# A change to a kernel

A Trainium2 kernel in raw Bass. Each change is traced through the code before it is run; then its result is given, and at the end why.

## The inputs

From the reference program:

~~~python
D_MODEL = 2048
BATCH = 1
SEQ = 256
DEPTH = 1
CHUNK = 64
CONV_WIDTH = D_MODEL
CONV_K = 3
SSM_WIDTH = D_MODEL // 2
SSM_GROUP = 16
SSM_GROUPS = SSM_WIDTH // SSM_GROUP
SSM_STATE = 64
DT_MIN = 0.001
DT_MAX = 0.1
RMS_EPS = 1e-6
_SIZES = (CONV_WIDTH, CONV_WIDTH, CONV_WIDTH, CONV_WIDTH,
          SSM_WIDTH, SSM_WIDTH,
          D_MODEL, D_MODEL)
N_IN = int(sum(_SIZES))
SPLITS = tuple(int(s) for s in np.cumsum(_SIZES)[:-1])
HEAD_DIM = 64
ATTN_WIDTH = D_MODEL // 2
RWKV_WIDTH = D_MODEL - ATTN_WIDTH
N_ATTN_HEADS = ATTN_WIDTH // HEAD_DIM
N_RWKV_HEADS = RWKV_WIDTH // HEAD_DIM
DILATED_PATTERNS = ((128, 1), (512, 4), (2048, 16))
REL_BUCKETS = 32
REL_MAX_DIST = 2048
RWKV_DECAY_RANK = max(32, int(round(1.8 * RWKV_WIDTH ** 0.5 / 32)) * 32)
RWKV_A_RANK = max(32, int(round(1.8 * RWKV_WIDTH ** 0.5 / 32)) * 32)
RWKV_GATE_RANK = max(32, int(round(0.6 * RWKV_WIDTH ** 0.8 / 32)) * 32)
IN_COLS = 3 * ATTN_WIDTH + RWKV_COLS
GN_EPS = 64e-5
def setup_inputs(seed=0):
    out = dict(first_inputs(seed))
    for name, value in second_inputs(seed + 1).items():
        if name != "x":
            out[name + "_2"] = value
    return out
def setup_inputs(seed=0):
    import zlib
    import numpy as np
    out = dict(_drawn_inputs(seed))
    spreads = {}
    factors = {'norm_g': 4.303,
     'a_re': 64.0,
     'a_im': 64.0,
     'log_dt': 64.0,
     'b_re': 64.0,
     'b_im': 64.0,
     'c_re': 64.0,
     'c_im': 64.0,
     'b_glu': 64.0,
     'rwkv_w_up_2': 2.884,
     'rwkv_a0_2': 3.196,
     'rwkv_k_k_2': 28.604,
     'rwkv_ln_w_2': 2.88,
     'rwkv_ln_b_2': 7.432}
    for name, (base, spread) in spreads.items():
        noise = np.random.default_rng([zlib.crc32(name.encode()), seed]).standard_normal(out[name].shape)
        drawn = base * np.exp(spread * noise) if base else spread * noise
        out[name] = __import__('jax').numpy.asarray(drawn.astype(out[name].dtype))
    for name, factor in factors.items():
        out[name] = (out[name] * factor).astype(out[name].dtype)
    return out
~~~

## The kernel

This version passes the check below. Parts that the changes do not touch are left out, as marked.

~~~python
import math
from contextlib import ExitStack
import numpy as np
import concourse.bass as bass
from concourse import mybir
F32 = mybir.dt.float32
F32R = mybir.dt.float32r
BF16 = mybir.dt.bfloat16
ALU = mybir.AluOpType
ACT = mybir.ActivationFunctionType
AX = mybir.AxisListType
P = 128
L = 256
# ... lines 14 to 49 left out
PCOLS = {}
# ... lines 51 to 60 left out
for _n, _w in [("iota", 256), ("inchunk", 256), ("ones", 128), ("hones", 128), ("ident", 128), ("maskg", 128),
# ... lines 62 to 93 left out
def hybrid_kernel(nc, wmain, wdown, bst_dram, cst_dram, par_dram, const_dram, x_dram, lora_dram,
                  gup_dram, bias_dram, out_dram):
    ctx = ExitStack()
    with ctx:
        base = -(-nc.sbuf_base // 64) * 64
        ctx.enter_context(nc.sbuf_tensor("arena", [P, nc.sbuf_usable_end // 4 - base // 4 - 32], F32))
# ... lines 100 to 102 left out
        def sem(name):
            return ctx.enter_context(nc.semaphore(name))
# ... lines 105 to 199 left out
        aux = ctx.enter_context(nc.psum_tensor("ps_aux", [P, 4, 512], F32))
# ... lines 201 to 205 left out
        def cst(name):
            c, w = CCOLS[name]
            return const[:, c:c + w]
        zero_b, mask_b = cst("zero").bitcast(BF16), cst("inchunk").bitcast(BF16)
        w_loaded = [sem(f"w_loaded{s}") for s in range(RING)]
        hi_ready, lo_ready, unit_used = sem("hi_ready"), sem("lo_ready"), sem("unit_used")
# ... lines 212 to 253 left out
        qk_free, bonus_out = [sem("qk_free0"), sem("qk_free1")], sem("bonus_out")
# ... lines 255 to 257 left out
        def hrow(h):
            return slice(64 * h, 64 * h + 64)
# ... lines 260 to 264 left out
        def bu_at(t):
            return aux[:, (0, 1, 3, 2)[t], :].rearrange("p (a n) -> p a n", a=2)
# ... lines 267 to 275 left out
        A, B, C = [aux[:, 0], aux[:, 1]], [aux[:, 2], aux[:, 3]], [main[:, 2], main[:, 3]]
        OUT = {"n2": A, "n2t": C, "vt": B, "n4": A, "n4t": C, "w2": B, "n8": A, "w4": C, "bkt": B, "w8": A, "x": C,
               "qt": B, "q": A, "md": C, "q2": B, "g1": C, "mt": A, "n": C, "sa": B, "y": A}
        G0, G2, S = aux[:, 0:2, :], aux[:, 2:4, :], aux[:, 2, :]
# ... lines 280 to 316 left out
        def _(pool):
            link = Links(pool, pool_link)
            pool.sem_inc(h_ready, GO)
            def scan_b(i):
                src = bst_dram[0] if isinstance(i, int) else bst_dram[bass.ds(i, 1)].rearrange("a p n -> p (a n)")
                pool.dma_start(bstage[:, :, :].rearrange("p a n -> p (a n)"), src).then_inc(b_loaded, 16)
            def scan_c(i):
                src = cp[:, 0, :, :, :].rearrange("p a b c -> p (a b c)") if isinstance(i, int) else (
                    cp[:, bass.ds(i, 1), :, :, :].rearrange("p z a b c -> p (z a b c)"))
                nc.gpsimd.tensor_copy(cstage[:, :, :, :].rearrange("p a b c -> p (a b c)"), src).then_inc(c_staged, 1)
# ... lines 327 to 377 left out
            def load_bias(s, src):
                pool.dma_start(biasb[:, s, :, :].rearrange("p h n -> p (h n)"), src).then_inc(bias_loaded[s], 16)
            def add_count(i, s):
                pool.wait_ge(bias_loaded[s], i * 16 + 16)
                nc.gpsimd.tensor_tensor(biasb[:, s, :, :], biasb[:, s, :, :],
                                        cst("lncount").unsqueeze(1).to_broadcast([P, 2, 384]), ALU.add)\
# ... lines 384 to 398 left out
        def _(act):
# ... lines 400 to 438 left out
            def drain(func, out, src, g):
                return nc.scalar.activation(out, src, func).then_inc(bank_free[g.c % 4], 1)
# ... lines 441 to 445 left out
            for b in range(8):
# ... lines 447 to 451 left out
                if b == 3:
                    act.wait_ge(ssq_ready, 1)
                    nc.scalar.activation(tmp[:, 0, :], aux[:, 3, 0:L], ACT.Sqrt, bias=eps0, scale=1.0 / D).then_inc(root_ready, 1)
# ... lines 455 to 462 left out
            def scan_parameters(b):
# ... lines 464 to 468 left out
                if b == 2:
# ... lines 470 to 474 left out
                    nc.scalar.activation(sv["cos"][:, :], sv["abs"][:, :], ACT.Sin, scale=-SIN_SCALE,
                                         bias=cst("halfpi")).then_inc(s_act, 1)
# ... lines 477 to 485 left out
            def angles(i):
                c, _ = CCOLS["iota"]
# ... lines 488 to 491 left out
            def trig(i):
# ... lines 493 to 496 left out
                nc.scalar.activation(cosi[:, :, :], cosi[:, :, :], ACT.Sin, scale=-SIN_SCALE,
                                     bias=cst("halfpi")).then_inc(trig_ready, 1)
# ... lines 499 to 582 left out
            def root(src, dst, scale, eps="eps"):
                nc.scalar.activation(dst, src, ACT.Sqrt, bias=cst(eps), scale=scale).then_inc(norm_root, 1)
            n0 = UNIT0["lora"]
            for b in range(3):
                split_hi(At(n0 + 2 * b + 3))
                split_hi(At(n0 + 2 * b + 4))
                if b == 0:
                    act.wait_ge(ms_ready, 1)
                    nc.scalar.activation(tmp[:, 0, :], tmp[:, 1, :], ACT.Sqrt).then_inc(norm_root, 1)
                    root(aux[:, 3, 0:L], sq[:, 1, :], 1.0 / D)
# ... lines 593 to 600 left out
            for b in range(24):
                split_hi(At(n0 + 2 * b + 3))
                split_hi(At(n0 + 2 * b + 4))
                if b < 8:
                    act.wait_ge(up_mm, b + 1)
                    nc.scalar.activation(sw[:, b, :], aux[:, b % 2, 0:L], ACT.Sigmoid, bias=par_c("w0", b))
                    nc.scalar.activation(aa[:, b, :], aux[:, 2 + b % 2, 0:L], ACT.Sigmoid, bias=par_c("a0", b))\
# ... lines 608 to 639 left out
            def aux_all(lo_, hi_):
                return aux[:, lo_:hi_, :].rearrange("p b n -> p (b n)").rearrange("p (j n) -> p j n", n=L)
# ... lines 642 to 648 left out
            def values(p):
# ... lines 650 to 652 left out
                nc.scalar.activation(vt[:, :, :].rearrange("p b n -> p (b n)"), aux[:, 2 + p % 2, L:2 * L], ACT.Copy)\
                    .then_inc(vt_sb, 1)
            def probs(p):
# ... lines 656 to 658 left out
                for h in range(2):
                    ins = nc.scalar.activation(pt[:, h, :], aux[:, h, 0:384], ACT.Copy)
# ... lines 661 to 694 left out
            def variance(i):
                act.wait_ge(gn_mm, 2 * i + 2)
                nc.scalar.activation(grt[:, :, :].rearrange("p j n -> p (j n)"), aux[:, 2, :], ACT.Copy).then_inc(gn_var, 1)
            def group_root(i, src):
                nc.scalar.activation(grt[:, :, :].rearrange("p j n -> p (j n)"), src, ACT.Ln, bias=cst("gneps"),
# ... lines 700 to 710 left out
            def core(i, last):
                def copy(name, dst):
                    act.wait_ge(core_mm, i * len(MM) + MM[name] + GO)
                    for h in range(2):
                        ins = nc.scalar.activation(dst[hrow(h), :, :].rearrange("p j n -> p (j n)"),
                                                   OUT[name][h][hrow(h), :], ACT.Copy)
# ... lines 717 to 722 left out
                for h in range(2):
                    ins = nc.scalar.activation(st[hrow(1 - h), :, h, :], OUT["vt"][h][hrow(1 - h), :]
# ... lines 725 to 753 left out
                for h in range(1 if last else 2):
                    ins = nc.scalar.activation(vr[hrow(h), :, toks(i)], OUT["y"][h][hrow(h), :]
# ... lines 756 to 761 left out
            nc.scalar.activation(gg[:, 0:1], cst("eps"), ACT.Ln)
            act.wait_ge(gn_mm, 2 * NCH)
            group_root(NCH - 1, aux[:, 2, :])
# ... lines 765 to 779 left out
            def ffn(i):
                for b in range(4):
                    split_hi(At(n0 + 2 * b + 3, 8, i))
                    split_hi(At(n0 + 2 * b + 4, 8, i))
                    if b == 0 and i is None:
                        act.wait_ge(norm_sum, 2)
                        root(aux[:, 3, 0:L], tmp[:, 0, :], 1.0 / D)
# ... lines 787 to 808 left out
            root(aux[:, 3, 0:L], tmp[:, 0, :], 1.0 / D)
        @block.vector
        def _(dve):
# ... lines 812 to 968 left out
            def conv(i, i0=0, last=False):
                for p, kind in enumerate(KINDS):
# ... lines 971 to 974 left out
                    if p == SCAN_Y:
                        dve.wait_ge(h_used, k * TPB + TPB + GO)
                        V.scalar_tensor_tensor(blk(ug, k), blk(ug, k), par_c("d_skip", k), aux[:, 2, 0:L], ALU.mult, ALU.add)\
# ... lines 978 to 1044 left out
            c1, _ = PCOLS["final_g"]
            c2, _ = PCOLS["norm1"]
            link(V.tensor_tensor(gg[:, :], par[:, c1:c1 + KB], par[:, c2:c2 + KB], ALU.mult))
# ... lines 1048 to 1073 left out
            for b in range(3):
                lead(At(n0 + 2 * b))
                if b == 0:
                    dve.wait_ge(norm_sum, 1)
                    link(V.tensor_scalar(tmp[:, 1, :], aux[:, 3, 0:L], EPS / D, EPS * EPS, ALU.mult, ALU.add))
                    V.scalar_tensor_tensor(tmp[:, 1, :], aux[:, 3, L:2 * L], 1.0 / D, tmp[:, 1, :], ALU.mult, ALU.add)\
# ... lines 1080 to 1099 left out
            for b in range(24):
# ... lines 1101 to 1117 left out
                if b == 12:
                    dve.wait_ge(head_mm, 1)
                    for c in range(4):
                        ins = V.tensor_scalar(rs[:, 2 * c:2 * c + 2, :].rearrange("p j n -> p (j n)"), aux[:, c, :], 1e-24, None,
# ... lines 1122 to 1146 left out
            def stage(i):
                t = tokens(i)
                for h in range(2):
                    V.tensor_copy(bkc[hrow(h), :, h, :], bb[hrow(h), :, t])
                    ins = V.tensor_copy(bkc[hrow(h), :, 1 - h, :], kr[hrow(h), :, t])
# ... lines 1152 to 1174 left out
            def outputs(p):
                dve.wait_ge(o_mm, p + 1)
                o = aux[:, 2 + p % 2, 0:L]
# ... lines 1178 to 1180 left out
            for b in range(24):
# ... lines 1182 to 1186 left out
                V.tensor_tensor(qkv[:, 3 * (s % 2) + c, :], main[:, b % 2, 0:L], rstd[:, :], ALU.mult).then_inc(qk_free[b % 2], 1)
                if b in (0, 1):
                    dve.wait_ge(head_mm, 2)
                    for c2 in range(2 * b, 2 * b + 2):
                        ins = V.tensor_tensor(sw[:, 2 * c2:2 * c2 + 2, :].rearrange("p j n -> p (j n)"), aux[:, c2, :],
# ... lines 1192 to 1200 left out
            def mask(name, h):
                c, w = CCOLS[name]
                return const[hrow(h), c:c + w].unsqueeze(1).to_broadcast([64, 8, w])
            def flat(t, h):
                return t[hrow(h), :, :].rearrange("p j n -> p (j n)")
            def heads(bank_, h):
                return bank_[h][hrow(h), :].rearrange("p (j n) -> p j n", n=CH)
# ... lines 1208 to 1213 left out
            def diagonal_and_rest(banks, which=(0, 1)):
                for h in which:
                    V.tensor_tensor(mat["n"][hrow(h), :, :], heads(banks, h), mask("mdiag", h), ALU.mult)
                    V.tensor_tensor(mat["f"][hrow(h), :, :], heads(banks, h), mask("moff", h), ALU.mult)
                    ins = V.tensor_tensor(mat["nt"][hrow(h), :, :], ga[hrow(h), h, :, :], mask("mdiagt", h), ALU.mult)
# ... lines 1219 to 1241 left out
            def centre(i):
                dve.wait_ge(gn_mm, 2 * i + 1)
                t = vr[:, :, tokens(i)]
                V.scalar_tensor_tensor(t, aux[:, 3, :].rearrange("p (j n) -> p j n", n=CH), -1.0 / 64, t, ALU.mult, ALU.add)\
# ... lines 1246 to 1269 left out
            def chunk(i, last=False):
# ... lines 1271 to 1275 left out
                def take(name, dst):
                    mm(name)
                    for h in range(2):
                        ins = V.tensor_copy(flat(dst, h), OUT[name][h][hrow(h), :])
                    done(name, ins)
                def plus(name, dst, old):
                    mm(name)
                    for h in range(2):
                        ins = V.tensor_tensor(flat(dst, h), flat(old, h), OUT[name][h][hrow(h), :], ALU.add)
# ... lines 1285 to 1294 left out
                for h in range(2):
                    V.memset(st[hrow(h), :, h, :], 0.0)
# ... lines 1297 to 1321 left out
                for h in range(2):
                    ins = V.tensor_copy(st[hrow(h), :, h, :], heads(OUT["sa"], h))
# ... lines 1324 to 1332 left out
                if last:
# ... lines 1334 to 1336 left out
                    V.tensor_copy(vr[hrow(1), :, tokens(i)], heads(OUT["y"], 1)).then_inc(y_half, 1)
# ... lines 1338 to 1372 left out
            x3_sum(KB - 1, KB - 1)
            V.memset(tmp[:, 1, 0:1], 0.0).then_inc(acc_ready, 1)
            n0, g0 = UNIT0["ffn"], BLOCK0["ffn"]
            def ffn(i):
                for b in range(4):
                    step(At(n0, 8, i), b)
                    g = At(g0 + b, 4, i)
                    if b == 0 and i is None:
                        dve.wait_ge(norm_root, 3)
                        V.reciprocal(rstd[:, :], tmp[:, 0, :]).then_inc(rstd_ready, 1)
                        dve.wait_ge(rstd_ready, 3)
                    if b % 2 == 0:
                        to_gate(g, At(b // 2, 2, i))
                    else:
                        k = At(b // 2, 2, i)
                        evac(V.tensor_tensor(tmp[:, 0, :], bank(g), rstd[:, :], ALU.mult), g)
                        dve.wait_ge(bank_free[g.c % 4], g.turns(4, 1))
                        dve.wait_ge(gate_out, k.v(1))
                        j = b // 2 if i is None else i * 2 + b // 2
                        link(V.tensor_tensor(f[:, b // 2, :], tmp[:, 0, :], gt[:, b // 2, :], ALU.mult))
                        split_value(f[:, b // 2, :], blk(ah, j), blk(al, j), act_ready)
            ffn(None)
            with dve.Fori(1, FB // 2) as i:
                link.loop(i, 4, 1)
                ffn(i)
            link.done(FB // 2 - 1)
            link(V.memset(acc[:, 0, :], 0.0))
            n0, g0 = UNIT0["down"], BLOCK0["down"]
            def down(i, c=0, last=False):
                for b in range(4):
                    for u in range(6):
                        if not (last and 6 * b + u + 3 >= 24):
                            split_lo(At(n0 + 24 * c + 6 * b + u + 3, 24, i), down_width((u + 3) % 6))
                    dve.wait_ge(unit_used, At(n0 + 24 * c + 6 * b + 6, 24, i).v())
                    g = At(g0 + 4 * c + b, 4, i)
                    j = c * 4 + b if i is None else i * 4 + b
                    xj = blk(x, j)
                    V.tensor_tensor(xj, xj, bank(g), ALU.add).then_inc(res_ready, 1)
                    dve.wait_ge(res_ready, j + (KB + 1))
                    dve.wait_ge(sq_ready, j + (2 * KB + 1))
                    if last and b == 3:
                        break
                    evac(V.tensor_tensor(acc[:, 0, :], acc[:, 0, :], sq[:, 0, :], ALU.add), g)
                    dve.wait_ge(bank_free[g.c % 4], g.turns(4, 1))
                    if last and b == 2:
                        V.memset(tmp[:, 1, 0:1], 0.0).then_inc(acc_ready, 1)
            with dve.Fori(0, 3) as i:
                down(i)
            down(None, 3, True)
            dve.wait_ge(norm_root, 4)
            link(V.reciprocal(rstd[:, :], tmp[:, 0, :]))
            dve.wait_ge(x_scaled, 1)
            for j0, j1 in OUT_PIECES:
                V.tensor_tensor(x[:, j0:j1, :], x[:, j0:j1, :], rstd[:, :].unsqueeze(1).to_broadcast([P, j1 - j0, L]), ALU.mult)\
                    .then_inc(out_ready, 1)
        @block.tensor
        def _(pe):
            for counted in (h_used, vt_mm, core_mm):
                pe.sem_inc(counted, GO)
            def unit(n, out, xs_, kb0, kbs, first, last, split=None):
                s = n.c % RING
                high, low = xs_ if isinstance(xs_, tuple) else (xs_[:, 0, :, :], xs_[:, 1, :, :])
                pe.wait_ge(lo_ready, n.v(1))
                for kk in range(kbs):
                    w = slice(kk * P, (kk + 1) * P)
                    k = kb0 + kk
                    if split and k % (split[2:] or (1,))[0] == 0:
                        pe.wait_ge(split[0], split[1] + k // (split[2:] or (1,))[0] + 1)
                    nc.tensor.matmul(out, whi[:, s, w], high[:, k, :], start=(first and kk == 0), stop=False)
                    nc.tensor.matmul(out, whi[:, s, w], low[:, k, :], start=False, stop=False)
                    ins = nc.tensor.matmul(out, wlo[:, s, w], high[:, k, :], start=False, stop=(last and kk == kbs - 1))
                ins.then_inc(unit_used, 1)
            def bank(g):
                return main[:, g.c % 4, 0:L]
            def free(g):
                if g.i is not None or g.c >= 4:
                    pe.wait_ge(bank_free[g.c % 4], g.turns(4))
            def whole(n, out, xs_, split=None):
                unit(n, out, xs_, 0, 8, True, False, split)
                unit(n + 1, out, xs_, 8, 8, False, True, split)
# ... lines 1453 to 1458 stand in the diff
                s = half
                pe.wait_ge(lo_ready, half + 1)
                for k in range(8 * half, 8 * half + 8):
                    w = slice((k - 8 * half) * P, (k - 8 * half + 1) * P)
                    if k % 4 == 0:
                        pe.wait_ge(raw_ready, k // 4 + 1)
                    nc.tensor.matmul(bank(At(g0)), whi[:, s, w], rawh[:, k, :], start=(k == 0), stop=False)
                    nc.tensor.matmul(bank(At(g0)), whi[:, s, w], rawl[:, k, :], start=False, stop=False)
                    ins = nc.tensor.matmul(bank(At(g0)), wlo[:, s, w], rawh[:, k, :], start=False, stop=(k == KB - 1))
                ins.then_inc(unit_used, 1)
            for b in range(1, 8):
                column(At(n0 + 2 * b), At(g0 + b), (rawh, rawl))
                if b == 2:
                    pe.wait_ge(ones_ready, 1)
                    pe.wait_ge(xsq_summed, 1)
                    for k in range(2):
                        ins = nc.tensor.matmul(aux[:, 3, 0:L], ones0, xsq[0][:, k, :], start=(k == 0), stop=(k == 1))
                    ins.then_inc(ssq_ready, 1)
            pe.wait_ge(xs_ready, len(PIECES))
            n0, g0 = UNIT0["zb"], BLOCK0["zb"]
            for b in range(8):
                column(At(n0 + 2 * b), At(g0 + b), xs)
            def scan_bu(i):
                pe.wait_ge(b_loaded, i * 16 + 16)
                pe.wait_ge(u_staged, i + 1)
                pe.wait_ge(bu_used, i * TPB + GO)
                pe.wait_ge(y_used, i + GO)
                for part in range(2):
                    for t in range(TPB):
                        rows = slice(32 * t, 32 * t + 32)
                        ins = nc.tensor.matmul(bu_at(t)[:, part, :], bstage[rows, part, :], ustage[rows, :],
                                               start=True, stop=True, tile_position=(32 * t, 0))
                        if part == 1:
                            ins.then_inc(bu_ready, 1)
            def scan_y(i):
                pe.wait_ge(c_staged, i + 1)
                pe.wait_ge(bu_used, i * TPB + TPB + GO)
                pe.wait_ge(h_ready, i * TPB + TPB + GO)
                for part in range(2):
                    for t in range(TPB):
                        ins = nc.tensor.matmul(aux[32 * t:32 * t + 32, 2, 0:L], cstage[:, t, part, :],
                                               hs[t // 2][:, t % 2, part, :],
                                               start=(part == 0), stop=(part == 1), tile_position=(0, 32 * t))
                        if part == 1:
                            ins.then_inc(h_used, 1)
            n0, g0 = UNIT0["conv"], BLOCK0["conv"]
            with pe.Fori(0, SB) as i:
                for p, kind in enumerate(KINDS):
                    if p == SCAN_BU:
                        scan_bu(i)
                    if p == SCAN_Y:
                        scan_y(i)
                    n = At(n0 + 2 * p, 20, i)
                    if kind == "cg":
                        pe.wait_ge(ga_copied, i * 2 + p // 5 + GO)
                    if kind == "ga":
                        g = At(g0 + conv_bank(p) - 2, 8, i)
                        pe.wait_ge(bank_free[g.c % 4], g.turns(4, 1))
                        whole(n, bank(g), xs)
# ... lines 1518 to 1523 stand in the diff
                        pe.wait_ge(ga_copied, KB + GO)
                    column(At(n0 + 2 * b, 8, i), At(g0 + b, 4, i), xs)
            n0, g0 = UNIT0["outa"], BLOCK0["outa"]
            pe.wait_ge(ya_ready, KB + 2)
            with pe.Fori(0, 4) as i:
                for b in range(4):
                    column(At(n0 + 2 * b, 8, i), At(g0 + b, 4, i), yas)
            n0, g0 = UNIT0["glu"], BLOCK0["glu"]
            for b in range(8):
                free(At(g0 + b))
                unit(At(n0 + b), bank(At(g0 + b)), ybs, 0, 8, True, True, (yb_ready, 0, 2) if b == 0 else None)
            n0, g0 = UNIT0["outb"], BLOCK0["outb"]
            with pe.Fori(0, 4) as i:
                for b in range(4):
                    free(At(g0 + b, 4, i))
                    unit(At(n0 + b, 4, i), bank(At(g0 + b, 4, i)), yos, 0, 8, True, True, (yo_ready, 0) if b == 0 else None)
            n0, g0 = UNIT0["wo"], BLOCK0["wo"]
            with pe.Fori(0, 4) as i:
                for b in range(4):
                    column(At(n0 + 2 * b, 8, i), At(g0 + b, 4, i), ms, (m_ready, 0) if b == 0 else None)
            def norm_total(n, w):
                pe.wait_ge(acc_ready, n - 1)
                nc.tensor.matmul(aux[:, 3, 0:w], cst("ones"), acc[:, :, :].rearrange("p a n -> p (a n)")[:, 0:w],
                                 start=True, stop=True).then_inc(norm_sum, 1)
            n0, g0 = UNIT0["lora"], BLOCK0["lora"]
            for b in range(3):
                g = At(g0 + b)
                free(g)
                unit(At(n0 + 2 * b), bank(g), ns, 0, 8, True, False, (in_ready, 0) if b == 0 else None)
                if b == 0:
                    norm_total(2, 2 * L)
                unit(At(n0 + 2 * b + 1), bank(g), ns, 8, 8, False, True, (in_ready, 0) if b == 0 else None)
            n0, g0 = UNIT0["rkv"], BLOCK0["rkv"]
            for j in range(8):
                column(At(n0 + 2 * j), At(g0 + j), ns)
                if j == 0:
                    pe.wait_ge(lora_loaded, 16)
                    pe.wait_ge(lo_act, 3)
                if j >= 2:
                    pe.wait_ge(up_act, j - 1)
                cols = slice(j * P, (j + 1) * P)
                nc.tensor.matmul(aux[:, j % 2, 0:L], lora[0:64, cols], lo[0:64, :], start=True, stop=True)
# ... lines 1566 to 1574 stand in the diff
            pe.wait_ge(kk_ready, 8)
            pe.wait_ge(up_act, 8)
            over_heads(rs).then_inc(head_mm, 1)
            with pe.Fori(3, 6) as i:
                for b in range(4):
                    column(At(n0 + 2 * b, 8, i), At(g0 + b, 4, i), ns)
            pe.wait_ge(bonus_ready, 1)
            pe.wait_ge(kk_clamped, 1)
            over_heads(rs).then_inc(head_mm, 1)
            def pair_scores(p):
                g = 3 * (p % 2)
                q, k = qkv[:, g, :], qkv[:, g + 1, :]
                for b in (3 * p + 1, 3 * p + 2):
                    pe.wait_ge(qk_free[b % 2], b // 2 + 1)
                pe.wait_ge(e_ready, 2 * p + GO)
                for h in range(2):
                    out = main[:, 2 + h, :]
                    nc.tensor.matmul(out[:, 0:P], q[hrow(h), 0:P], k[hrow(h), 0:P], start=True, stop=True)
                    ins = nc.tensor.matmul(out[:, P:384], q[hrow(h), P:L], k[hrow(h), :], start=True, stop=True)
                ins.then_inc(sc_mm, 1)
            def pair_values(p):
                if p >= 2:
                    pe.wait_ge(att_ready, p - 1 + GO)
                for b in range(2):
                    ins = nc.tensor.transpose(aux[:, 2 + p % 2, L + b * P:L + (b + 1) * P],
                                              qkv[:, 3 * (p % 2) + 2, b * P:(b + 1) * P], cst("ident"))
                ins.then_inc(vt_mm, 1)
            def pair_probs(p):
                pe.wait_ge(pn_ready, 2 * p + 2)
                pe.wait_ge(pt_sb, p + GO)
                for h in range(2):
                    for b in range(3):
                        ins = nc.tensor.transpose(aux[:, h, b * P:(b + 1) * P], eb[:, h, b * P:(b + 1) * P], cst("ident"))
                ins.then_inc(pt_mm, 1)
            def pair_output(p):
                pe.wait_ge(pt_sb, p + 1 + GO)
                pe.wait_ge(vt_sb, p + 1)
                for h in range(2):
                    out = aux[hrow(h), 2 + p % 2, 0:L]
                    nc.tensor.matmul(out, vt[:, 0, hrow(h)], pt[:, h, 0:L], start=True, stop=False)
                    ins = nc.tensor.matmul(out[:, P:L], vt[:, 1, hrow(h)], pt[:, h, L:384], start=False, stop=True)
                ins.then_inc(o_mm, 1)
            for g in range(BLOCK0["qkv"] - 3, BLOCK0["qkv"] - 1):
                pe.wait_ge(bank_free[g % 4], g // 4 + 1)
            n0 = UNIT0["qkv"]
            for b in range(24):
                s, c = divmod(b, 3)
                if b >= 2:
                    pe.wait_ge(qk_free[b % 2], b // 2)
                whole(At(n0 + 2 * b), main[:, b % 2, 0:L], ns)
                if b == 3:
                    for g in (BLOCK0["qkv"] - 4, BLOCK0["qkv"] - 1):
# ... lines 1627 to 1636 stand in the diff
            def toks(i):
                return slice(i * CH, (i + 1) * CH)
            def every_head(banks, fn):
                for j in range(8):
                    for h in range(2):
                        ins = nc.tensor.matmul(banks[h][hrow(h), j * CH:(j + 1) * CH], *fn(j, h), start=True, stop=True)
                return ins
            def by_halves(banks, fn):
                for h in range(2):
                    nc.tensor.matmul(banks[h][hrow(h), :], zero_b[hrow(h), :], mask_b[hrow(h), :], start=True, stop=False)
                for j in range(8):
                    for h in range(2):
                        nc.tensor.matmul(banks[h][hrow(h), j * CH:(j + 1) * CH], *fn(j, h), start=False, stop=False)
            def by_whole(banks, fn):
                for j in range(8):
                    for h in range(2):
                        ins = nc.tensor.matmul(banks[h][hrow(h), j * CH:(j + 1) * CH], *fn(j, h), start=False, stop=(j == 7))
                return ins
            def with_a_and_r(i, h, banks):
                for j in range(8):
                    ins = nc.tensor.matmul(banks[:, j // 4, (j % 4) * P:(j % 4 + 1) * P],
                                           bkc[hrow(h), j, :, :].rearrange("p a n -> p (a n)"),
                                           abr[hrow(h), :, j, toks(i)], start=True, stop=True)
                return ins
            def a_with_b(i, banks):
                return every_head(banks, lambda j, h: (ba[hrow(h), j, toks(i)], bkc[hrow(h), j, h, :]))
            def gate_block(j):
                cols = slice(j * P, (j + 1) * P)
                out = main[:, j // 2 % 2, (j % 2) * L:(j % 2 + 1) * L]
                nc.tensor.matmul(out, gup[:, 0, cols], sgl[:, 0, :], start=True, stop=False)
                ins = nc.tensor.matmul(out, gup[0:32, 1, cols], sgl[0:32, 1, :], start=False, stop=True)
                if j % 4 == 3:
                    ins.then_inc(gu_mm, 4)
            def sum_heads(src, out):
                nc.tensor.matmul(out.rearrange("p (j n) -> p j n", n=CH), cst("hones"), src, start=True, stop=True)\
                    .then_inc(gn_mm, 1)
            pair_scores(PAIRS - 1)
            pair_values(PAIRS - 1)
            pair_output(PAIRS - 2)
            pe.wait_ge(gup_loaded, 16)
            for b in range(2):
                pe.wait_ge(qk_free[b], 12)
            for j in range(4):
                gate_block(j)
            pair_probs(PAIRS - 1)
            pe.wait_ge(staged, 1)
            pe.wait_ge(gate_sb, 2)
            with_a_and_r(0, 0, main[:, 0:2, :]).then_inc(core_pre, 1)
            with_a_and_r(0, 1, main[:, 2:4, :]).then_inc(core_pre, 1)
            pair_output(PAIRS - 1)
            a_with_b(0, A).then_inc(core_pre, 1)
            pe.wait_ge(gr_taken, 1)
            for j in range(4, 8):
                gate_block(j)
            pe.wait_ge(att_ready, PAIRS + GO)
            n0 = UNIT0["wouta"]
            blocks = [0]
            def wout(count):
                for _ in range(count):
                    j, k = divmod(blocks[0], 8)
                    s, out, w = (n0 + j) % RING, main[:, j % 2, 0:L], slice(k * P, k * P + P)
                    if k == 0:
                        pe.wait_ge(lo_ready, n0 + j + 1)
                        if j >= 2:
                            pe.wait_ge(wa_free[j % 2], j // 2)
                    nc.tensor.matmul(out, whi[:, s, w], atth[:, k, :], start=(k == 0), stop=False)
                    nc.tensor.matmul(out, whi[:, s, w], attl[:, k, :], start=False, stop=False)
                    ins = nc.tensor.matmul(out, wlo[:, s, w], atth[:, k, :], start=False, stop=(k == 7))
                    if k == 7:
                        ins.then_inc(unit_used, 1)
                    blocks[0] += 1
            for i in range(NCH):
                last = i == NCH - 1
                def dv(name, back=0):
                    pe.wait_ge(core_dve, (i - back) * len(DV) + DV[name])
                def ac(name, back=0):
                    pe.wait_ge(core_act, (i - back) * len(AC) + AC[name])
                def done(name, ins):
                    ins.then_inc(core_mm, steps(MM, MM_NEXT, name, last))
                def prod(name, w, v):
                    done(name, every_head(OUT[name], lambda j, h: (mat[w][hrow(h), j, :], mat[v][hrow(h), j, :])))
                if i:
                    dv("w1", 1)
                    ac("y", 1)
                    sum_heads(vr[:, :, toks(i - 1)], aux[:, 3, :])
# ... lines 1722 to 1728 left out
                for j in range(8):
                    for h in range(2):
                        ins = nc.tensor.matmul(OUT["vt"][h][hrow(1 - h), j * CH:(j + 1) * CH], vr[hrow(h), j, toks(i)],
                                               const[hrow(h), cm:cm + CH], start=True, stop=True)
# ... lines 1733 to 1749 left out
                for j in range(8):
                    ins = nc.tensor.transpose(OUT["bkt"][j // 4][:, (j % 4) * P:(j % 4 + 1) * P],
                                              bkc[:, j, :, :].rearrange("p a n -> p (a n)"), cst("ident"))
                done("bkt", ins)
                wout(2)
                ac("n8")
                dv("w4")
                prod("w8", "n2", "w")
                wout(1)
                ac("bkt")
                by_halves(OUT["x"], lambda j, h: (ba[hrow(h), j, toks(i)], state[hrow(h), j, :]))
                done("x", by_whole(OUT["x"], lambda j, h: (ga[:, h, j, :], st[:, j, h, :])))
                if i:
                    pe.wait_ge(gn_sq, i)
                    sum_heads(gsq[:, :, :], aux[:, 2, :])
                if not last:
                    wout(2)
                dv("w8")
                if i:
                    pe.wait_ge(gn_var, i)
                prod("qt", "f", "w")
                prod("q", "w", "f")
                ac("x")
                done("md", every_head(OUT["md"], lambda j, h: (mat["w"][hrow(h), j, :], const[hrow(h), cm:cm + CH])))
                wout(2 if not last else 1)
                dv("qt")
                ac("q")
                prod("q2", "nt", "n")
                if not last:
                    pe.wait_ge(staged, i + 2)
                    done("g0", with_a_and_r(i + 1, 0, G0))
                    wout(1)
                else:
                    wout(2)
                ac("q2")
                dv("t1")
                ac("md")
                prod("g1", "n4", "n2t")
                if not last:
                    done("g2", with_a_and_r(i + 1, 1, G2))
                wout(2)
                if not last:
                    dv("gm0")
                dv("g1")
                prod("mt", "md", "n4t")
                if not last:
                    wout(2)
                    done("n", a_with_b(i + 1, OUT["n"]))
                    wout(3)
                    dv("gm1")
                else:
                    wout(2)
                ac("mt")
                done("sa", every_head(OUT["sa"], lambda j, h: (mat["n2"][hrow(h), j, :], xv[hrow(h), j, :])))
                if not last:
                    wout(3)
                dv("sa")
                by_halves(OUT["y"], lambda j, h: (state[hrow(h), j, :], br[hrow(h), j, toks(i)]))
                done("y", by_whole(OUT["y"], lambda j, h: (st[:, j, h, :], grs[i % 2][:, h, j, :])))
                if not last:
                    wout(2)
                    for j in range(8):
                        for h in range(2):
                            ins = nc.tensor.matmul(S[hrow(h), j * CH:(j + 1) * CH], bkt[:, j, hrow(h)], st[:, j, h, :],
                                                   start=True, stop=True)
                    done("s", ins)
                    wout(6)
                assert blocks[0] == 8 * sum(PART[:i + 1])
            pe.wait_ge(core_act, NCH * len(AC))
            pe.wait_ge(y_half, 1)
            sum_heads(vr[:, :, toks(NCH - 1)], aux[:, 3, :])
            wout(6)
            pe.wait_ge(gn_sq, NCH)
            sum_heads(gsq[:, :, :], aux[:, 2, :])
            wout(10)
            assert blocks[0] == 8 * KB
            pe.wait_ge(rwkv_ready, 1)
            n0, g0 = UNIT0["woutb"], BLOCK0["woutb"]
            for b in range(KB):
                if b < 4 and (g0 + b) % 4 < 2:
                    pe.wait_ge(wa_free[(g0 + b) % 4], KB // 2)
                free(At(g0 + b))
                unit(At(n0 + b), bank(At(g0 + b)), (rwh, rwl), 0, 8, True, True)
            n0, g0 = UNIT0["ffn"], BLOCK0["ffn"]
            for b in range(4):
# ... lines 1835 to 1840 stand in the diff
            n0, g0 = UNIT0["down"], BLOCK0["down"]
            pe.wait_ge(act_ready, FB - 2)
            with pe.Fori(0, KB // 4) as i:
                for b in range(4):
                    g = At(g0 + b, 4, i)
                    free(g)
                    for u in range(6):
                        if b == 0 and u == 5:
                            pe.wait_ge(act_ready, FB)
                        unit(At(n0 + 6 * b + u, 24, i), bank(g), acts, 8 * u, down_width(u) // P, u == 0, u == 5)
            pe.wait_ge(acc_ready, 3)
            nc.tensor.matmul(aux[:, 3, 0:L], cst("ones"), acc[:, 0, :], start=True, stop=False)
            pe.wait_ge(sq_ready, 3 * KB)
            nc.tensor.matmul(aux[:, 3, 0:L], cst("ones"), sq[:, 0, :], start=False, stop=True).then_inc(norm_sum, 1)
def _columns(w, cols):
    k = w.shape[0] // P
    return w[:, cols].reshape(k, P, P).transpose(1, 0, 2).reshape(P, k * P)
def _units(w, cols):
    return list(_columns(w, cols).reshape(P, -1, U).transpose(1, 0, 2))
def _rows(v):
    return np.asarray(v).reshape(-1, P).T
def _stream(w_in, w_out_a, w_glu, w_out_b, w_o, w_in_2, w_out_2, w_gate_up):
    def blk(start, j):
        return slice(start + j * P, start + (j + 1) * P)
    v, bg, cg, za, u, zb, ga, gb = (0, 2048, 4096, 6144, 8192, 9216, 10240, 12288)
    out = []
    for j in range(8):
        out += _units(w_in, blk(u, j))
    for j in range(8):
        out += _units(w_in, blk(zb, j))
    for j in range(16):
        for start in (za, v, cg, bg, ga):
            out += _units(w_in, blk(start, j))
    for j in range(16):
        out += _units(w_in, blk(gb, j))
    for j in range(16):
        out += _units(w_out_a, blk(0, j))
    for j in range(8):
        out += _units(w_glu, blk(0, j))
    for j in range(16):
        out += _units(w_out_b, blk(0, j))
    for j in range(16):
        out += _units(w_o, blk(0, j))
    z = 3 * 1024
    lo = np.concatenate([w_in_2[:, z + 3072:z + 3360], np.zeros((D, 96), np.float32)], axis=1)
    for j in range(3):
        out += _units(lo, blk(0, j))
    for start in (1024, 0, 2048):
        for j in range(8):
            out += _units(w_in_2, blk(z + start, j))
    for j in range(8):
        for start in (0, 1024, 2048):
            out += _units(w_in_2, blk(start, j))
    for half in range(2):
        for j in range(16):
            out.append(_units(w_out_2, blk(0, j))[half])
    for j in range(FB):
        out += _units(w_gate_up, blk(0, j)) + _units(w_gate_up, blk(FFN, j))
    assert len(out) == UNITS_MAIN
    return np.stack(out)
def _bucket(dist):
    if dist < 16:
        return dist
    big = 16 + int(np.float32(np.log(np.float32(dist) / np.float32(16))) / np.float32(math.log(2048 / 16)) * np.float32(16))
    return min(big, 31)
def _spans():
    q = np.arange(P)[:, None]
    return np.concatenate([q - np.arange(P)[None, :], q + P - np.arange(L)[None, :]], axis=1)
def _constants():
    c = np.zeros((P, NCONST), np.float32)
    def put(name, a):
        at, w = CCOLS[name]
        c[:a.shape[0], at:at + w] = a
    n, m = np.arange(P)[:, None], np.arange(P)[None, :]
    put("iota", np.tile(np.arange(L, dtype=np.float32), (P, 1)))
    put("inchunk", np.tile((np.arange(L) % CH > 0).astype(np.float32), (P, 1)))
    put("round", np.full((P, 1), ROUND))
    put("ones", np.ones((P, P)))
    put("hones", (n // 64 == m // 64).astype(np.float32))
    put("ident", np.eye(P))
# ... lines 1921 to 1978 left out
    which = np.vectorize(_bucket)(np.maximum(_spans(), 0))
# ... lines 1980 to 1994 left out
~~~

## The check

Each version is built for the chip and then run in the instruction-level simulator with its race detector on. The run must end, and the outputs must be finite and agree with the reference within bounds. A version can fail by a data race, a semaphore race, a deadlock, NaN or inf, wrong values, a read of memory that it has not written, or a refusal by the build. The simulator fills memory that was never written with NaN and refuses most reads of bytes that still belong to an earlier tile.

## Change 1, to the kernel above

~~~diff
--- before.py
+++ after.py
@@ -1453,6 +1453,9 @@
             def column(n, g, xs_, split=None):
                 free(g)
                 whole(n, bank(g), xs_, split)
+            def half_rows(b):
+                for h in range(2):
+                    nc.tensor.matmul(aux[:, b + h, 0:L], cst("ident")[hrow(h), :], cst("iota")[hrow(h), :], start=True, stop=True)
             n0, g0 = UNIT0["u"], BLOCK0["u"]
             free(At(g0))
             for half in range(2):
@@ -1518,6 +1521,7 @@
                     else:
                         column(n, At(g0 + conv_bank(p), 8, i), xs)
             n0, g0 = UNIT0["gb"], BLOCK0["gb"]
+            half_rows(0)
             with pe.Fori(0, 4) as i:
                 for b in range(4):
                     if b == 2:
@@ -1566,9 +1570,11 @@
                 nc.tensor.matmul(aux[:, 2 + j % 2, 0:L], lora[64:128, cols], lo[64:128, :], start=True, stop=True)\
                     .then_inc(up_mm, 1)
             def over_heads(src):
-                for c in range(4):
-                    ins = nc.tensor.matmul(aux[:, c, :], cst("hones"), src[:, 2 * c:2 * c + 2, :]
-                                           .rearrange("p j n -> p (j n)"), start=True, stop=True)
+                for c0, c1 in ((0, 1), (2, 3), (1, 0), (3, 2)):
+                    for h, c in ((0, c0), (1, c1)):
+                        ins = nc.tensor.matmul(aux[hrow(h), c, :], cst("hones")[hrow(h), hrow(h)],
+                                               src[hrow(h), 2 * c:2 * c + 2, :].rearrange("p j n -> p (j n)"),
+                                               start=True, stop=True)
                 return ins
             for b in range(8, 12):
                 column(At(n0 + 2 * b), At(g0 + b), ns)
@@ -1627,10 +1633,10 @@
                         pe.wait_ge(bank_free[g % 4], g // 4 + 1)
                     pe.wait_ge(bonus_out, 2)
                 if c == 0 and s >= 1:
-                    pair_scores(s - 1)
                     pair_values(s - 1)
                     if s >= 2:
                         pair_output(s - 2)
+                    pair_scores(s - 1)
                 if c == 2 and s >= 1:
                     pair_probs(s - 1)
             cm, _ = CCOLS["eye64"]
@@ -1835,6 +1841,7 @@
                 column(At(n0 + 2 * b), At(g0 + b), x3s, (in_ready, KB) if b == 0 else None)
                 if b == 0:
                     norm_total(3, L)
+                    half_rows(0)
             with pe.Fori(1, FB // 2) as i:
                 for b in range(4):
                     column(At(n0 + 2 * b, 8, i), At(g0 + b, 4, i), x3s)
~~~

### Trace

1. The hunks in diff order.
 - (a) A new `half_rows(b)`: two matmuls, K=64, M=128, N=256. They read `ident` and `iota` rows 0-63 and 64-127 and write `aux` banks b and b+1, columns 0:256. No semaphore is involved.
 - (b) `half_rows(0)` after the conv loop, before "gb": aux banks 0 and 1.
 - (c) `over_heads`: four K=128, M=128 matmuls become eight K=64, M=64 matmuls over aux banks 0-3. The returned instruction still carries `head_mm`.
 - (d) In the qkv loop `pair_scores(s - 1)` moves behind `pair_values(s - 1)` and `pair_output(s - 2)`: main banks 2 and 3, `sc_mm`, `vt_mm`, `o_mm`.
 - (e) `half_rows(0)` after `norm_total(3, L)`: aux banks 0 and 1 again.

2. Legality of (a). The stationary operand is [64,128] and the moving operand [64,256]; both start at partition 0 or 64, and the contraction rows match. The output is 256 fp32 = 1024 bytes inside one 2 KiB bank. `CCOLS` lists "iota" 256 and "ident" 128 wide, so the columns fit. Row tile 0 goes to bank 0 and row tile 64 to bank 1. The Trainium skill (PSUM page) forbids concurrent writes of different row tiles into one bank; here `aux[:, b + h, 0:L]` gives each its own bank, which closes the point inside the helper.

3. Who initialises the constants before (b)? `iota` feeds `angles` on the scalar engine, whose results go through `trig_ready` into the scan. The tensor engine waits for scan results with `pe.wait_ge(h_ready, i * TPB + TPB + GO)` in the same loop, so a transitive order from the constant load is plausible. The load lines are left out, including whether `ident` comes in the same transfer as `iota`. Later use of `ident` in `pair_values` shows only that it is loaded eventually. This remains a small residue.

4. Does (b) overwrite live scan data? `bu_at(t)` puts t=0,1,2,3 in banks 0,1,3,2. On the first trip `scan_bu(0)` waits `bu_used` for GO, writes, and increments `bu_ready` four times. `scan_y(0)` waits `bu_used` for 4+GO (TPB is 4 from the four-entry map); on a middle trip i=3 the wait is for 16+GO, and on the last i=SB-1 for 4·SB+GO. Every bank-0 and bank-1 reader has therefore released them before the tensor engine leaves the loop, by `pe.wait_ge(bu_used, i * TPB + TPB + GO)`. The scan's y output lies in bank 2 and is not touched.

5. Row tiles around (b). Bank 1 was last written by row tile 32 (t=1); half 1 writes it from row tile 64. The earlier write was consumed before the wait of step 4, so the two cannot overlap. The next writer of banks 0 and 1 is `aux[:, j % 2, 0:L]` in "rkv": bank 1 at j=1 from row tile 0. Many full-height matmuls, with semaphore waits, lie between, and the skill states that matmuls start and complete in program order. The "rkv" matmuls use start=True, so the accumulate bits and values left by the helper are overwritten.

6. Values in (c). `hones` is 1 where n // 64 == m // 64, so its off-diagonal 64x64 blocks are zero. Output rows 0-63 need only input rows 0-63, and likewise for 64-127. The pair list gives (h,c): (0,0),(1,1),(0,2),(1,3),(0,1),(1,0),(0,3),(1,2). All eight combinations occur once, so all four banks are completely written. M=64 at partition 0 or 64 agrees with the operand rows' tile; `every_head` writes `banks[h][hrow(h), ...]` from `[hrow(h)...]` operands, the same tile shape. N = 2·256 = 512 fills one bank exactly.

7. Could two row tiles meet in one bank in (c)? Neighbours hit banks 0/1, 2/3, 1/0, 3/2. At the seam, number 4 is (1,3) and number 5 is (0,1). Number 5 shares bank 1 with number 2, but number 4 uses the same row tile as number 2 and precedes number 5 in issue. Equal-length streams through one tile run one after another, so number 2 has streamed before number 5 starts. Bank 0 is revisited by number 6 after number 1, with number 3 and number 5 on tile 0 between. The two halves also lie in different quadrants, so neither `start=True` clears the other's bits and the measured bank-and-quadrant collision does not arise.

8. Completion in (c). `over_heads(rs).then_inc(head_mm, 1)` rides on the eighth matmul. Program-order completion makes that cover all eight. The vector engine reads four banks after `dve.wait_ge(head_mm, 1)`. The second call stays behind `bonus_ready` and `kk_clamped`, the first behind `up_act` 8 and `kk_ready` 8. Closed.

9. Data in (d). At b=3 (s=1) the `bank_free` and `bonus_out` waits precede the moved call, so main banks 2 and 3 are still guarded. Order is now values(0), scores(0); at s=2 values(1), output(0), scores(1); at s=7 values(6), output(5), scores(6). The tail keeps its old order. `pair_scores` retains its own `qk_free` and `e_ready` waits.

10. Does anything lean on `vt_mm` or `o_mm` to prove that scores have finished reading q and k? The buffer `qkv[:, 3 * (s % 2) + c, :]` is rewritten at slot s, while scores(s-2) read it in slot s-1. The rewrite takes its input from `main[:, b % 2, 0:L]`, produced by `whole` of b=3s, issued after scores(s-2). Because matmuls complete in order, whatever wait makes that product readable also covers the scores. The wait itself is in lines left out, but the data dependence forces one.

11. Can (d) deadlock? Before scores(s-1), the tensor engine now needs `att_ready` s-2+GO, thus outputs(s-3), and `pt_sb` s-1+GO, `vt_sb` s-1, thus the scalar copies of pair s-2. outputs(s-3) depends on an output matmul from slot s-1; the probabilities of s-2 were transposed in slot s-1 at c == 2. All matmul inputs are older than scores(s-1). A cycle would arise if the scalar engine queued the exponential of pair s-1 ahead of `probs(s-2)` or `values(s-2)`, or the vector engine its work on scores(s-1) ahead of outputs(s-3). Those call sites are left out, and no printed line shows such a queue order.

12. Row tiles in (d). scores writes bank 2 from row tile 0 and bank 3 from row tile 64; both matmuls of one h share the tile. The next instruction is a full-height `whole` into main bank 0 or 1. Closed by `out = main[:, 2 + h, :]`.

13. Live data at (e). The last use of aux 0 and 1 is OUT["y"] = A in the last chunk; half 0 is read by the scalar engine and half 1 by the vector engine. The tensor engine passes `pe.wait_ge(core_act, NCH * len(AC))` and `pe.wait_ge(y_half, 1)` beforehand. The norm lies in bank 3, which the scalar root may be reading, a different bank. Nothing later in the program reads banks 0 and 1.

14. Weighing. No printed line produces a failure. The riskiest new access is the helper's first write of aux banks 0 and 1, closed by the `bu_used` wait in `scan_y`. The remaining risks are the unseen scalar and vector queue order around pair s-1, which would give a hang, and the unseen constant load. The forecast is a pass.

Verdict before the run: it passes the check (chance of passing: 77 in 100).

### Result

The version failed with a data race.

~~~text
RaceCondition: Single-core race (core 0)
READ(qkv_120) without proper synchronization with prior op WRITE(qkv_120) which is DVE instruction #1067, but this READ is only synchronized with DVE instructions through #1065.
Prior Instruction I-4409 : DVE TensorTensor wait:S[unit_used]>=372 out=[dt.float32@qkv_120_set+512:[[1536, 128], [1, 256]]] in=[dt.float32@ps_main_set:[[2048, 128], [1, 256]], dt.float32@rstd_55_set:[[256, 128], [1, 256]]] op=AluOpType.mult  update:S[qk_free0]++1
Current Instruction I-9477 :  PE Matmult wait:S[bonus_out]>=2 out=[dt.float32@ps_aux_set+1280:[[2048, 128], [1, 128]]] in=[dt.float32@const_54_set+768:[[1700, 128], [1, 128]], dt.float32@qkv_120_set+512:[[1536, 128], [1, 128]]] start_tensor_calc=True stop_tensor_calc=True is_transpose=True tile_size=(128, 128) tile_position=(0, 0) 
~~~

## Trying a fix

The prior write is the vector engine's `V.tensor_tensor(qkv[:, 3 * (s % 2) + c, :], ...)`: offset 512 is 2·256, slot 2, the v block of pair 0 (b=2). It increments `qk_free[0]` to 2. The reader is the first transpose in `pair_values(0)`, at b=3, after `bonus_out` 2. By then the tensor engine has waited on `qk_free` only for `qk_free[1]` at 1 from b=3 and `qk_free[0]` at 1 from b=2, which is the multiply of b=1 at most. The missing wait, `qk_free[b % 2]` at b // 2 + 1 for b=3p+2, stands in `pair_scores`, which used to run first. Moving it behind `pair_values(s - 1)` set the race off, at every s. `pair_values` must supply its own wait; that keeps the new order. `pair_scores` keeps both waits, and the tail still calls it first.

~~~diff
--- before.py
+++ after.py
@@ -1600,4 +1600,5 @@
                 ins.then_inc(sc_mm, 1)
             def pair_values(p):
+                pe.wait_ge(qk_free[p % 2], (3 * p + 2) // 2 + 1)
                 if p >= 2:
                     pe.wait_ge(att_ready, p - 1 + GO)
~~~

For b=3p+2 the parity is p % 2, and for p=0 the count is 2, exactly the increment of the reported write. The product of b=3p+2 is issued before the call, so the added wait adds no cycle, and in the tail it repeats a met wait. Hidden risk remains: scores now follow waits on `att_ready`, `pt_sb` and `vt_sb`, and the left-out scalar and vector order may deadlock. The helper at the ffn start was likely not reached. A pass is favoured. Chance of passing: 77 in 100.

The patched version passed the check.

The run confirms that the added wait removes the reported race and that the feared deadlock does not arise; the patched version was not run on a chip. It cures the fault, adds no more order than the read needs, and keeps the new call order. "at every s" is proven only for s=1: for later pairs `pn_ready` may cover the write, in left-out lines. The wait could equally stand before `pair_values(s - 1)` in the loop.

## Why change 1 failed

The overview page of the Trainium skill says that engines run in parallel and synchronise only through semaphores. So the transposes need a wait that can only be met after the vector multiply that writes their own v block. Before the change the waits inside `pair_scores`, called first, gave it. A chip is exposed too: the matmuls of `whole` at b=3 may give the write time, but they do not order it.

The trace in hindsight. Step 9 stopped short. It noted rightly that "`pair_scores` retains its own `qk_free` and `e_ready` waits", but did not ask which other reader those waits had also served.

Step 1 shows the same gap: item (d) lists `sc_mm`, `vt_mm` and `o_mm` but not `qk_free`. Step 10 examined the later overwrite of `qkv`, not the first write before the moved-up read. Step 14's "No printed line produces a failure" is therefore false: the vector multiply with its `qk_free` increment, the loop's wait and the waits inside `pair_scores` are all printed. Its list of remaining risks, an unseen queue order and an unseen constant load, is false too, since it leaves this read out.

By the `qk_free` waits the gap recurs: at s=2, b=6, the loop has asked for blocks 3 and 4, and pair 1 needs block 5. Whether the `pn_ready` wait of `pair_probs(0)` at b=5 happens to cover it lies in lines left out. The tail is safe because `pair_scores(PAIRS - 1)` still comes first.

The deadlock doubted in step 11 did not occur: the patched version keeps this order, with one more wait, and passed.

To carry over. When a call on one engine's queue is moved behind others, list the waits inside it and check whether each call now ahead of it read data that those waits covered, counting the semaphore values still reached without them.
